# Two-layer encoder: mixed attention and gating, cross-attention, convolutional gated feed-forward

A Trainium2 kernel in Tile, and a series of changes to it. Each change is traced through the code, then its result is given.

The kernel keeps the residual `x` for 256 tokens in SBUF as two blocks of 128 and runs two layers of mixer, memory cross-attention and feed-forward on it. `wunit` loads a weight piece into a `raw` tile by DMA, and `split` turns it into a high part `h` (ScalarE copy) and a remainder `lo` (VectorE subtract). `mm_nat` and `mm_T` sum three products of these parts in PSUM, where `acc` takes two slots of two banks, `att` three banks and `fil` one. Norms, rotary embedding, softmax and the convolution run on ScalarE, VectorE and GpSimd between the matmuls. Tile derives waits from the tile accesses, and the number of slots of each tag bounds how many of its tiles are live together.

## The inputs

The reference program's inputs, by name, type and shape:

~~~text
x: float32 [1, 256, 1024]
mem: float32 [1, 256, 1024]
positions: int32 [1, 256]
mix_pre_g: float32 [2, 1024]
mix_post_g: float32 [2, 1024]
w_in: float32 [2, 1024, 1952]
mla_cq_g: float32 [2, 384]
mla_ckv_g: float32 [2, 256]
mla_w_uq: float32 [2, 384, 768]
mla_w_ukv: float32 [2, 256, 1024]
sgu_norm_g: float32 [2, 4, 64]
sgu_w_s: float32 [2, 4, 128, 128]
sgu_b_s: float32 [2, 4, 128]
diff_lam_q1: float32 [2, 32]
diff_lam_k1: float32 [2, 32]
diff_lam_q2: float32 [2, 32]
diff_lam_k2: float32 [2, 32]
diff_sub_g: float32 [2, 64]
w_mix_out: float32 [2, 1024, 1024]
mem_pre_g: float32 [2, 1024]
mem_post_g: float32 [2, 1024]
mem_kv_g: float32 [2, 1024]
mem_w_q: float32 [2, 1024, 1024]
mem_w_kv: float32 [2, 1024, 2048]
mem_w_o: float32 [2, 1024, 1024]
ffn_pre_g: float32 [2, 1024]
ffn_post_g: float32 [2, 1024]
ffn_w_up: float32 [2, 1024, 5632]
ffn_conv_w: float32 [2, 3, 5632]
ffn_conv_b: float32 [2, 5632]
ffn_w_down: float32 [2, 2816, 1024]
~~~

## The kernel

This version passes the check below.

~~~python
import math
from contextlib import ExitStack
import numpy as np
import concourse.bass as bass
import concourse.tile as tile
from concourse import mybir
from concourse.masks import make_identity
from concourse._compat import with_exitstack
F32 = mybir.dt.float32
F32R = mybir.dt.float32r
I32 = mybir.dt.int32
AF = mybir.ActivationFunctionType
ALU = mybir.AluOpType
AX = mybir.AxisListType
PSUM = bass.MemoryType.PSUM
P = 128
D = 1024
S = 256
NB = S // P
KD = D // P
DEPTH = 2
EPS = 1e-6
THETA = 500000.0
H_A, NOPE, ROPE, VA = 8, 64, 32, 64
DQA = NOPE + ROPE
Q_LORA, KV_LORA = 384, 256
G_S, GD_S = 4, 64
W_S = G_S * GD_S
H_C, QK_C, V_C, ROT_C = 4, 32, 64, 16
X_H, X_D = 4, 256
D_FF = 2816
NF = D_FF // P
UNIT = 1024
@with_exitstack
def encoder(ctx, tc, a, out):
    nc = tc.nc
    V, A_, G, T = nc.vector, nc.scalar, nc.gpsimd, nc.tensor
    const = ctx.enter_context(tc.tile_pool(name="const", bufs=1))
    wp = ctx.enter_context(tc.tile_pool(name="wp", bufs=1))
    act = ctx.enter_context(tc.tile_pool(name="act", bufs=1))
    sm = ctx.enter_context(tc.tile_pool(name="sm", bufs=1))
    pp = ctx.enter_context(tc.tile_pool(name="pp", bufs=1, space=PSUM))
    uid = [0]
    def nm(s):
        uid[0] += 1
        return f"{s}_{uid[0]}"
    def t4(dt=F32):
        return act.tile([P, UNIT], dt, tag="t4", bufs=12, name=nm("t4"))
    def t2(dt=F32):
        return act.tile([P, 512], dt, tag="t2", bufs=11, name=nm("t2"))
    def big():
        return act.tile([P, 2048], F32R, tag="big", bufs=6, name=nm("big"))
    def psum2():
        return pp.tile([P, 2, 512], F32, tag="acc", bufs=2, name=nm("acc"))
    def psum1(tag="att", bufs=3):
        return pp.tile([P, 512], F32, tag=tag, bufs=bufs, name=nm(tag))
    def small(n, tag, bufs=4):
        return sm.tile([P, n], F32, tag=tag, bufs=bufs, name=nm(tag))
    ident = const.tile([P, P], F32, name="ident")
    make_identity(nc, ident)
    nhalf = const.tile([P, 8], F32, name="nhalf")
    G.memset(nhalf, -0.5)
    x = const.tile([P, NB, D], F32, name="x")
    xin = a["x"].rearrange("o (b p) d -> p (o b) d", p=P)
    for b in range(NB):
        nc.sync.dma_start(x[:, b, :], xin[:, b, :])
    hTH = const.tile([P, KD, S], F32R, name="hTH")
    hTL = const.tile([P, KD, S], F32R, name="hTL")
    def split(h, lo, src):
        A_.activation(h, src, AF.Copy)
        V.tensor_tensor(lo, src, h.bitcast(F32), op=ALU.subtract)
    def bload(src, n, tag, bufs):
        t = sm.tile([P, n], F32, tag=tag, bufs=bufs, name=nm(tag))
        G.dma_start(t, src.partition_broadcast(P))
        return t
    def rstd_from(ss, n, dim, bufs=4):
        ms = small(n, "ms", bufs)
        V.tensor_scalar(ms, ss, 1.0 / dim, EPS, op0=ALU.mult, op1=ALU.add)
        r = small(n, "rstd", bufs)
        G.tensor_tensor(r, ms, nhalf[:, :n], op=ALU.pow)
        return r
    def rms_rows(src, junk, dim):
        ss = small(1, "ss")
        A_.activation(junk, src, AF.Square, accum_out=ss)
        return rstd_from(ss, 1, dim)
    def to_T(src, kt_n, dH, dL, b):
        for j in range(0, kt_n, 4):
            w = min(4, kt_n - j)
            ps = psum1()
            for i in range(w):
                T.transpose(ps[:, i * P:(i + 1) * P], src[:, (j + i) * P:(j + i + 1) * P], ident)
            pv = ps.rearrange("p (k t) -> p k t", t=P)[:, :w, :]
            split(dH[:, j:j + w, b * P:(b + 1) * P], dL[:, j:j + w, b * P:(b + 1) * P], pv)
    def prenorm(src, gB, dH, dL, b):
        h = t4()
        r = rms_rows(src, h, D)
        V.scalar_tensor_tensor(h, src, r, gB, op0=ALU.mult, op1=ALU.mult)
        to_T(h, KD, dH, dL, b)
    def postnorm(acc, gB, b):
        y = t4()
        src = acc.rearrange("p a n -> p (a n)")
        r = rms_rows(src, y, D)
        V.scalar_tensor_tensor(y, src, r, gB, op0=ALU.mult, op1=ALU.mult)
        V.tensor_tensor(x[:, b, :], x[:, b, :], y, op=ALU.add)
    def wunit(src, k, n, pre="", bufs=(3, 4, 4)):
        raw = wp.tile([P, UNIT], F32, tag=pre + "raw", bufs=bufs[0], name=nm(pre + "raw"))
        rv = raw[:, :k * n].rearrange("p (k n) -> p k n", n=n)
        nc.sync.dma_start(rv, src.rearrange("(k p) n -> p k n", p=P))
        h = wp.tile([P, UNIT], F32R, tag=pre + "wh", bufs=bufs[1], name=nm(pre + "wh"))
        lo = wp.tile([P, UNIT], F32R, tag=pre + "wl", bufs=bufs[2], name=nm(pre + "wl"))
        split(h[:, :k * n], lo[:, :k * n], raw[:, :k * n])
        return (h[:, :k * n].rearrange("p (k n) -> p k n", n=n),
                lo[:, :k * n].rearrange("p (k n) -> p k n", n=n))
    def mm_nat(outs, sH, sL, wHs, wLs, start, stop):
        for i, (o, w) in enumerate(zip(outs, wHs)):
            T.matmul(o, sH, w, start=start, stop=False)
        for o, w in zip(outs, wLs):
            T.matmul(o, sH, w, start=False, stop=False)
        for o, w in zip(outs, wHs):
            T.matmul(o, sL, w, start=False, stop=stop)
    def mm_T(o, wH, wL, sH, sL, start, stop):
        T.matmul(o, wH, sH, start=start, stop=False)
        T.matmul(o, wH, sL, start=False, stop=False)
        T.matmul(o, wL, sH, start=False, stop=stop)
    def blk(b):
        return slice(b * P, (b + 1) * P)
    def nat_chunk(w, c0, n, kper, acc, by_block=False):
        units = [(k, wunit(w[k * P:(k + kper) * P, c0:c0 + n], kper, n)) for k in range(0, KD, kper)]
        order = ([(b, u) for b in range(NB) for u in units] if by_block
                 else [(b, u) for u in units for b in range(NB)])
        for b, (k, (wH, wL)) in order:
            for i in range(kper):
                kt = k + i
                mm_nat([acc[:, b, :n]], hTH[:, kt, blk(b)], hTL[:, kt, blk(b)],
                       [wH[:, i, :]], [wL[:, i, :]], kt == 0, kt == KD - 1)
    def nat_full(w, kt_n, sget, accs, lag=2):
        units = {}
        for step in range(kt_n + lag):
            if step < kt_n:
                units[step] = wunit(w[step * P:(step + 1) * P, :], 1, D)
            for b, kt in ((0, step), (1, step - lag)):
                if 0 <= kt < kt_n:
                    wH, wL = units[kt]
                    sH, sL = sget(kt, b)
                    mm_nat([accs[b][:, 0, :], accs[b][:, 1, :]], sH, sL,
                           [wH[:, 0, :512], wH[:, 0, 512:]], [wL[:, 0, :512], wL[:, 0, 512:]],
                           kt == 0, kt == kt_n - 1)
    pos_i = sm.tile([P, NB], I32, name="pos_i")
    G.dma_start(pos_i, a["positions"].rearrange("o (b p) -> p (o b)", p=P))
    pos_f = sm.tile([P, NB], F32, name="pos_f")
    V.tensor_copy(pos_f, pos_i)
    invf = sm.tile([P, 16], F32, name="invf")
    for i in range(16):
        G.memset(invf[:, i:i + 1], float(np.float32(THETA ** (-2.0 * i / ROPE))))
    ang = sm.tile([P, NB, 16], F32, name="ang")
    for b in range(NB):
        V.tensor_scalar(ang[:, b, :], invf, pos_f[:, b:b + 1], None, op0=ALU.mult)
    kk = sm.tile([P, NB, 16], F32, name="kk")
    MAGIC = 12582912.0
    V.tensor_scalar(kk, ang, 1.0 / (2 * math.pi), MAGIC, op0=ALU.mult, op1=ALU.add)
    V.tensor_scalar(kk, kk, -MAGIC, None, op0=ALU.add)
    C1 = 6.28125
    C2 = 253.0 / 2 ** 17
    C3 = 2 * math.pi - C1 - C2
    for c in (C1, C2, C3):
        V.scalar_tensor_tensor(ang, kk, -c, ang, op0=ALU.mult, op1=ALU.add)
    V.tensor_scalar(ang, ang, 3.1415925, -3.1415925, op0=ALU.min, op1=ALU.max)
    sin1 = sm.tile([P, NB, 16], F32, name="sin1")
    A_.activation(sin1, ang, AF.Sin)
    V.scalar_tensor_tensor(ang, ang, -1.0, ang, op0=ALU.mult, op1=ALU.max)
    V.tensor_scalar(ang, ang, -1.0, math.pi / 2, op0=ALU.mult, op1=ALU.add)
    cos1 = sm.tile([P, NB, 16], F32, name="cos1")
    A_.activation(cos1, ang, AF.Sin)
    cosA = const.tile([P, NB, 32], F32, name="cosA")
    sinA = const.tile([P, NB, 32], F32, name="sinA")
    cosD = const.tile([P, NB, 16], F32, name="cosD")
    sinD = const.tile([P, NB, 16], F32, name="sinD")
    for c, s, n, st in ((cosA, sinA, 16, 1), (cosD, sinD, 8, 2)):
        V.tensor_copy(c[:, :, :n], cos1[:, :, ::st])
        V.tensor_copy(c[:, :, n:], cos1[:, :, ::st])
        V.tensor_scalar(s[:, :, :n], sin1[:, :, ::st], -1.0, None, op0=ALU.mult)
        V.tensor_copy(s[:, :, n:], sin1[:, :, ::st])
    def rope(out_v, src, n, rot, cs, sn):
        hf = rot // 2
        ta = sm.tile([P, 256], F32, tag="ropeA", bufs=2, name=nm("ropeA"))[:, :n * rot].rearrange("p (n r) -> p n r", r=rot)
        tb = sm.tile([P, 256], F32, tag="ropeB", bufs=2, name=nm("ropeB"))[:, :n * rot].rearrange("p (n r) -> p n r", r=rot)
        V.tensor_tensor(ta, src, cs.unsqueeze(1).broadcast_to([P, n, rot]), op=ALU.mult)
        V.tensor_tensor(tb[:, :, :hf], src[:, :, hf:], sn[:, :hf].unsqueeze(1).broadcast_to([P, n, hf]), op=ALU.mult)
        V.tensor_tensor(tb[:, :, hf:], src[:, :, :hf], sn[:, hf:].unsqueeze(1).broadcast_to([P, n, hf]), op=ALU.mult)
        V.tensor_tensor(out_v, ta, tb, op=ALU.add)
    lams = []
    for l in range(DEPTH):
        lam_init = 0.8 - 0.6 * math.exp(-0.3 * l)
        e = []
        for i in ("1", "2"):
            q = bload(a["diff_lam_q" + i][l], QK_C, "lamv", 4)
            k = bload(a["diff_lam_k" + i][l], QK_C, "lamv", 4)
            pr = small(QK_C, "lamp", 2)
            V.tensor_tensor(pr, q, k, op=ALU.mult)
            s_ = small(1, "lams", 2)
            V.tensor_reduce(s_, pr, axis=AX.X, op=ALU.add)
            ee = small(1, "lame", 4)
            A_.activation(ee, s_, AF.Exp)
            e.append(ee)
        nl = const.tile([P, 1], F32, name=nm("nlam"))
        V.tensor_tensor(nl, e[1], e[0], op=ALU.subtract)
        V.tensor_scalar(nl, nl, -lam_init, None, op0=ALU.add)
        lams.append((nl, lam_init))
    def mem_T(l):
        mTH, mTL = [big().rearrange("p (k t) -> p k t", t=S) for _ in range(2)]
        gB = bload(a["mem_kv_g"][l], D, "gB", 2)
        mem = a["mem"].rearrange("o (b p) d -> p (o b) d", p=P)
        for b in range(NB):
            m = t4()
            nc.sync.dma_start(m, mem[:, b, :])
            prenorm(m, gB, mTH, mTL, b)
        return mTH, mTL
    def mem_kv(l, mTH, mTL):
        w = a["mem_w_kv"][l]
        kcH, kcL = [big().rearrange("p (k t) -> p k t", t=S) for _ in range(2)]
        vcH, vcL = [big().rearrange("p (b n) -> p b n", b=NB) for _ in range(2)]
        for c in range(0, D, 256):
            us = [wunit(w[k * P:(k + 4) * P, c:c + 256], 4, 256) for k in (0, 4)]
            for m in range(2):
                ps = psum1("fil", 1)
                for kt in range(KD):
                    wH, wL = us[kt // 4]
                    mm_T(ps[:, :S], wH[:, kt % 4, blk(m)], wL[:, kt % 4, blk(m)],
                         mTH[:, kt, :], mTL[:, kt, :], kt == 0, kt == KD - 1)
                split(kcH[:, c // P + m, :], kcL[:, c // P + m, :], ps[:, :S])
        for c in range(0, D, 256):
            us = [wunit(w[k * P:(k + 4) * P, D + c:D + c + 256], 4, 256) for k in (0, 4)]
            for b in range(NB):
                ps = psum1("fil", 1)
                for kt in range(KD):
                    wH, wL = us[kt // 4]
                    mm_nat([ps[:, :256]], mTH[:, kt, blk(b)], mTL[:, kt, blk(b)],
                           [wH[:, kt % 4, :]], [wL[:, kt % 4, :]], kt == 0, kt == KD - 1)
                split(vcH[:, b, c:c + 256], vcL[:, b, c:c + 256], ps[:, :256])
        return kcH, kcL, vcH, vcL
    def softmax_exp(ps):
        nm_ = small(NB, "nmax", 6)
        sv = ps.rearrange("p (b k) -> p b k", b=NB)
        V.tensor_reduce(nm_, sv, axis=AX.X, op=ALU.max, negate=True)
        e = t2().rearrange("p (b k) -> p b k", b=NB)
        ssum = small(NB, "psum", 12)
        for b in range(NB):
            A_.activation(e[:, b, :], sv[:, b, :], AF.Exp, bias=nm_[:, b:b + 1],
                          accum_out=ssum[:, b:b + 1])
        return e, ssum
    def transpose_p(e):
        ps = psum1()
        pv = ps.rearrange("p (k b q) -> p k b q", k=NB, b=NB)
        for b in range(NB):
            for k in range(NB):
                T.transpose(pv[:, k, b, :], e[:, b, blk(k)], ident)
        return ps
    for l in range(DEPTH):
        nlam, lam_init = lams[l]
        w_in = a["w_in"][l]
        gB = bload(a["mix_pre_g"][l], D, "gB", 2)
        for b in range(NB):
            prenorm(x[:, b, :], gB, hTH, hTL, b)
        gcq = bload(a["mla_cq_g"][l], Q_LORA, "gcq", 1)
        gckv = bload(a["mla_ckv_g"][l], KV_LORA, "gckv", 1)
        gsgu = bload(a["sgu_norm_g"][l].rearrange("g c -> (g c)"), W_S, "gsgu", 1)
        gsub = bload(a["diff_sub_g"][l], V_C, "gsub", 1)
        gsc = small(V_C, "gsc", 1)
        V.tensor_scalar(gsc, gsub, 1.0 - lam_init, None, op0=ALU.mult)
        acc_cq = psum2()
        nat_chunk(w_in, 0, Q_LORA, 2, acc_cq, by_block=True)
        acc_kv = psum2()
        nat_chunk(w_in, Q_LORA, KV_LORA + ROPE, 2, acc_kv)
        cqTH, cqTL = [t4(F32R)[:, :3 * S].rearrange("p (k t) -> p k t", t=S) for _ in range(2)]
        ckTH, ckTL = [t2(F32R).rearrange("p (k t) -> p k t", t=S) for _ in range(2)]
        krs = []
        for b in range(NB):
            c = t2()[:, :Q_LORA]
            r = rms_rows(acc_cq[:, b, :Q_LORA], c, Q_LORA)
            V.scalar_tensor_tensor(c, acc_cq[:, b, :Q_LORA], r, gcq, op0=ALU.mult, op1=ALU.mult)
            to_T(c, 3, cqTH, cqTL, b)
        for b in range(NB):
            c = t2()[:, :KV_LORA]
            r = rms_rows(acc_kv[:, b, :KV_LORA], c, KV_LORA)
            V.scalar_tensor_tensor(c, acc_kv[:, b, :KV_LORA], r, gckv, op0=ALU.mult, op1=ALU.mult)
            to_T(c, 2, ckTH, ckTL, b)
            kr = small(ROPE, "kr", 2)
            rope(kr.unsqueeze(1), acc_kv[:, b, KV_LORA:KV_LORA + ROPE].unsqueeze(1), 1, ROPE, cosA[:, b, :], sinA[:, b, :])
            krs.append(kr)
        acc_d = psum2()
        nat_chunk(w_in, 1184, 512, 2, acc_d)
        dT = t4().rearrange("p (k t) -> p k t", t=S)
        for b in range(NB):
            dn = t2()
            A_.activation(dn, acc_d[:, b, :], AF.Copy)
            dv_ = dn.rearrange("p (n d) -> p n d", d=QK_C)
            rope(dv_[:, :, :ROT_C], acc_d[:, b, :].rearrange("p (n d) -> p n d", d=QK_C)[:, :, :ROT_C],
                 16, ROT_C, cosD[:, b, :], sinD[:, b, :])
            ps = psum1()
            for i in range(4):
                T.transpose(ps[:, blk(i)], dn[:, blk(i)], ident)
            pv = ps.rearrange("p (k t) -> p k t", t=P)
            A_.activation(dT[:, 0:2, blk(b)], pv[:, 0:2, :], AF.Copy, scale=QK_C ** -0.5)
            V.tensor_copy(dT[:, 2:4, blk(b)], pv[:, 2:4, :])
        acc_z = psum2()
        nat_chunk(w_in, 672, 512, 2, acc_z)
        zg = t4().rearrange("p (b n) -> p b n", b=NB)
        for b in range(NB):
            A_.activation(zg[:, b, :], acc_z[:, b, :], AF.Gelu_apprx_tanh)
        acc_v = psum2()
        nat_chunk(w_in, 1696, 256, 4, acc_v)
        dval = t2().rearrange("p (b n) -> p b n", b=NB)
        A_.activation(dval, acc_v[:, :, :256], AF.Copy)
        qT = [t4().rearrange("p (h t) -> p h t", t=S) for _ in range(2)]
        kT = [t4().rearrange("p (h t) -> p h t", t=S) for _ in range(2)]
        us = [wunit(a["mla_w_uq"][l][k * P:(k + 1) * P, :], 1, 768) for k in range(3)]
        for b in range(NB):
            acc = psum2()
            for k in range(3):
                wH, wL = us[k]
                mm_nat([acc[:, 0, :384], acc[:, 1, :384]], cqTH[:, k, blk(b)], cqTL[:, k, blk(b)],
                       [wH[:, 0, :384], wH[:, 0, 384:]], [wL[:, 0, :384], wL[:, 0, 384:]], k == 0, k == 2)
            qn = t4()[:, :768]
            for hh in range(2):
                sv = acc[:, hh, :384].rearrange("p (h d) -> p h d", d=DQA)
                dv_ = qn[:, hh * 384:(hh + 1) * 384].rearrange("p (h d) -> p h d", d=DQA)
                A_.activation(dv_[:, :, :NOPE], sv[:, :, :NOPE], AF.Copy)
                rope(dv_[:, :, NOPE:], sv[:, :, NOPE:], 4, ROPE, cosA[:, b, :], sinA[:, b, :])
            for hh in range(2):
                ps = psum1()
                for i in range(4):
                    T.transpose(ps[:DQA, blk(i)], qn[:, (hh * 4 + i) * DQA:(hh * 4 + i + 1) * DQA], ident)
                A_.activation(qT[hh][:DQA, :, blk(b)], ps[:DQA, :].rearrange("p (h t) -> p h t", t=P),
                              AF.Copy, scale=DQA ** -0.5)
        va = t4().rearrange("p (b h d) -> p b h d", b=NB, h=H_A)
        us = [wunit(a["mla_w_ukv"][l][k * P:(k + 1) * P, :], 1, D) for k in range(2)]
        for b in range(NB):
            acc = psum2()
            for k in range(2):
                wH, wL = us[k]
                mm_nat([acc[:, 0, :], acc[:, 1, :]], ckTH[:, k, blk(b)], ckTL[:, k, blk(b)],
                       [wH[:, 0, :512], wH[:, 0, 512:]], [wL[:, 0, :512], wL[:, 0, 512:]], k == 0, k == 1)
            av = acc.rearrange("p a (h d) -> p (a h) d", d=NOPE + VA)
            kn = t4()[:, :H_A * DQA].rearrange("p (h d) -> p h d", d=DQA)
            V.tensor_copy(kn[:, :, NOPE:], krs[b].unsqueeze(1).broadcast_to([P, H_A, ROPE]))
            A_.activation(kn[:, :, :NOPE], av[:, :, :NOPE], AF.Copy)
            V.tensor_copy(va[:, b, :, :], av[:, :, NOPE:])
            for hh in range(2):
                ps = psum1()
                for i in range(4):
                    T.transpose(ps[:DQA, blk(i)], kn[:, hh * 4 + i, :], ident)
                V.tensor_copy(kT[hh][:DQA, :, blk(b)], ps[:DQA, :].rearrange("p (h t) -> p h t", t=P))
        mix = [t4(), t4()]
        wsn = t2().rearrange("p (g s) -> p g s", g=G_S)
        G.dma_start(wsn, a["sgu_w_s"][l].rearrange("g t s -> t g s"))
        bsn = sm.tile([G_S, P], F32, tag="bsn", name=nm("bsn"))
        G.dma_start(bsn, a["sgu_b_s"][l])
        ps = psum1()
        for g in range(G_S):
            T.transpose(ps[:, blk(g)], wsn[:, g, :], ident)
        wsT = t2()
        A_.activation(wsT, ps, AF.Copy)
        ps = psum1()
        T.transpose(ps[:, :G_S], bsn, ident[:G_S, :G_S])
        bs = small(G_S, "bs", 1)
        V.tensor_copy(bs, ps[:, :G_S])
        vg = [zg[:, b, W_S:].rearrange("p (g c) -> p g c", c=GD_S) for b in range(NB)]
        vn = t2().rearrange("p (b n) -> p b n", b=NB)
        for b in range(NB):
            vb = vn[:, b, :].rearrange("p (g c) -> p g c", c=GD_S)
            mu = small(G_S, "mu", 2)
            V.tensor_reduce(mu, vg[b], axis=AX.X, op=ALU.add)
            V.tensor_scalar(mu, mu, 1.0 / GD_S, None, op0=ALU.mult)
            V.tensor_tensor(vb, vg[b], mu.unsqueeze(2).broadcast_to([P, G_S, GD_S]), op=ALU.subtract)
            sq = t2()[:, :W_S].rearrange("p (g c) -> p g c", c=GD_S)
            V.tensor_tensor(sq, vb, vb, op=ALU.mult)
            ss = small(G_S, "ssg", 2)
            V.tensor_reduce(ss, sq, axis=AX.X, op=ALU.add)
            r = rstd_from(ss, G_S, GD_S)
            V.tensor_tensor(vb, vb, r.unsqueeze(2).broadcast_to([P, G_S, GD_S]), op=ALU.mult)
            V.tensor_tensor(vn[:, b, :], vn[:, b, :], gsgu, op=ALU.mult)
        ps = psum1()
        pv = ps.rearrange("p (g b c) -> p g b c", g=G_S, b=NB)
        for g in range(G_S):
            T.matmul(pv[:, g, :, :], wsT[:, blk(g)], vn[:, :, g * GD_S:(g + 1) * GD_S], start=True, stop=True)
        for g in range(G_S):
            for b in range(NB):
                V.scalar_tensor_tensor(mix[b][:, 512 + g * GD_S:512 + (g + 1) * GD_S], pv[:, g, b, :], bs[:, g:g + 1],
                                       zg[:, b, g * GD_S:(g + 1) * GD_S], op0=ALU.add, op1=ALU.mult)
        pso = psum1()
        po = pso.rearrange("p (b h d) -> p b h d", b=NB, h=H_C)
        s0s = small(NB * H_C, "s0s", 2).rearrange("p (b h) -> p b h", b=NB)
        for h in range(H_C):
            es = []
            for c in range(2):
                g = 2 * h + c
                rows = slice((g % 4) * QK_C, (g % 4 + 1) * QK_C)
                ps = psum1()
                for b in range(NB):
                    T.matmul(ps[:, b * S:(b + 1) * S], dT[rows, g // 4, blk(b)], dT[rows, 2 + g // 4, :],
                             start=True, stop=True, tile_position=((g % 4) * QK_C, 0))
                es.append(softmax_exp(ps))
            (e0, s0), (e1, s1) = es
            V.tensor_copy(s0s[:, :, h], s0)
            cf = small(NB, "cf", 2)
            V.reciprocal(cf, s1)
            V.tensor_tensor(cf, cf, s0, op=ALU.mult)
            V.tensor_scalar(cf, cf, nlam, None, op0=ALU.mult)
            for b in range(NB):
                V.scalar_tensor_tensor(e0[:, b, :], e1[:, b, :], cf[:, b:b + 1], e0[:, b, :], op0=ALU.mult, op1=ALU.add)
            pt = transpose_p(e0)
            ptS = t2().rearrange("p (k q) -> p k q", k=NB)
            A_.activation(ptS, pt.rearrange("p (k q) -> p k q", k=NB), AF.Copy)
            for b in range(NB):
                for k in range(NB):
                    T.matmul(po[:, b, h, :], ptS[:, k, blk(b)], dval[:, k, h * V_C:(h + 1) * V_C],
                             start=(k == 0), stop=(k == NB - 1))
        V.reciprocal(s0s, s0s)
        oc = t2().rearrange("p (b h d) -> p b h d", b=NB, h=H_C)
        V.tensor_tensor(oc, po, s0s.unsqueeze(3).broadcast_to([P, NB, H_C, V_C]), op=ALU.mult)
        sq = t2().rearrange("p (b h d) -> p b h d", b=NB, h=H_C)
        V.tensor_tensor(sq, oc, oc, op=ALU.mult)
        ss = small(NB * H_C, "sso", 1)
        V.tensor_reduce(ss, sq.rearrange("p b h d -> p (b h) d"), axis=AX.X, op=ALU.add)
        r = rstd_from(ss, NB * H_C, V_C)
        for b in range(NB):
            ov = oc[:, b, :, :]
            V.tensor_tensor(ov, ov, r[:, b * H_C:(b + 1) * H_C].unsqueeze(2).broadcast_to([P, H_C, V_C]), op=ALU.mult)
            V.tensor_tensor(mix[b][:, 768:].rearrange("p (h d) -> p h d", d=V_C), ov,
                            gsc.unsqueeze(1).broadcast_to([P, H_C, V_C]), op=ALU.mult)
        for hh in range(2):
            pso = psum1()
            po = pso.rearrange("p (b h d) -> p b h d", b=NB, h=4)
            s0s = small(NB * 4, "s0s", 2).rearrange("p (b h) -> p b h", b=NB)
            for i in range(4):
                ps = psum1()
                for b in range(NB):
                    T.matmul(ps[:, b * S:(b + 1) * S], qT[hh][:DQA, i, blk(b)], kT[hh][:DQA, i, :], start=True, stop=True)
                e0, s0 = softmax_exp(ps)
                V.tensor_copy(s0s[:, :, i], s0)
                pt = transpose_p(e0)
                ptS = t2().rearrange("p (k q) -> p k q", k=NB)
                A_.activation(ptS, pt.rearrange("p (k q) -> p k q", k=NB), AF.Copy)
                for b in range(NB):
                    for k in range(NB):
                        T.matmul(po[:, b, i, :], ptS[:, k, blk(b)], va[:, k, hh * 4 + i, :],
                                 start=(k == 0), stop=(k == NB - 1))
            V.reciprocal(s0s, s0s)
            for b in range(NB):
                V.tensor_tensor(mix[b][:, hh * 256:(hh + 1) * 256].rearrange("p (h d) -> p h d", d=VA), po[:, b, :, :],
                                s0s[:, b, :].unsqueeze(2).broadcast_to([P, 4, VA]), op=ALU.mult)
        for b in range(NB):
            to_T(mix[b], KD, hTH, hTL, b)
        gB = bload(a["mix_post_g"][l], D, "gB", 2)
        accs = [psum2(), psum2()]
        nat_full(a["w_mix_out"][l], KD, lambda kt, b: (hTH[:, kt, blk(b)], hTL[:, kt, blk(b)]), accs)
        for b in range(NB):
            postnorm(accs[b], gB, b)
        gB = bload(a["mem_pre_g"][l], D, "gB", 2)
        for b in range(NB):
            prenorm(x[:, b, :], gB, hTH, hTL, b)
        mTH, mTL = mem_T(l)
        kcH, kcL, vcH, vcL = mem_kv(l, mTH, mTL)
        qcH = [t4(F32R).rearrange("p (k t) -> p k t", t=S) for _ in range(2)]
        qcL = [t4(F32R).rearrange("p (k t) -> p k t", t=S) for _ in range(2)]
        w = a["mem_w_q"][l]
        for c in range(0, D, 256):
            us = [wunit(w[k * P:(k + 4) * P, c:c + 256], 4, 256) for k in (0, 4)]
            acc = psum2()
            for m in range(2):
                for kt in range(KD):
                    wH, wL = us[kt // 4]
                    mm_T(acc[:, m, :S], wH[:, kt % 4, blk(m)], wL[:, kt % 4, blk(m)],
                         hTH[:, kt, :], hTL[:, kt, :], kt == 0, kt == KD - 1)
                dt_ = c // P + m
                q32 = t2()[:, :S]
                A_.activation(q32, acc[:, m, :S], AF.Copy, scale=X_D ** -0.5)
                split(qcH[dt_ // 4][:, dt_ % 4, :], qcL[dt_ // 4][:, dt_ % 4, :], q32)
        xo = [t4(), t4()]
        for h in range(X_H):
            ps = psum1()
            for b in range(NB):
                for i in range(2):
                    dt_ = 2 * h + i
                    qh, ql = qcH[dt_ // 4][:, dt_ % 4, blk(b)], qcL[dt_ // 4][:, dt_ % 4, blk(b)]
                    mm_nat([ps[:, b * S:(b + 1) * S]], qh, ql, [kcH[:, dt_, :]], [kcL[:, dt_, :]], i == 0, i == 1)
            e0, s0 = softmax_exp(ps)
            pt = transpose_p(e0)
            pH = t2(F32R).rearrange("p (k q) -> p k q", k=NB)
            pL = t2(F32R).rearrange("p (k q) -> p k q", k=NB)
            split(pH, pL, pt.rearrange("p (k q) -> p k q", k=NB))
            pso = psum1()
            for b in range(NB):
                for k in range(NB):
                    mm_nat([pso[:, b * X_D:(b + 1) * X_D]], pH[:, k, blk(b)], pL[:, k, blk(b)],
                           [vcH[:, k, h * X_D:(h + 1) * X_D]], [vcL[:, k, h * X_D:(h + 1) * X_D]], k == 0, k == NB - 1)
            rs = small(NB, "rs", 2)
            V.reciprocal(rs, s0)
            for b in range(NB):
                A_.activation(xo[b][:, h * X_D:(h + 1) * X_D], pso[:, b * X_D:(b + 1) * X_D], AF.Copy, scale=rs[:, b:b + 1])
        for b in range(NB):
            to_T(xo[b], KD, hTH, hTL, b)
        gB = bload(a["mem_post_g"][l], D, "gB", 2)
        accs = [psum2(), psum2()]
        nat_full(a["mem_w_o"][l], KD, lambda kt, b: (hTH[:, kt, blk(b)], hTL[:, kt, blk(b)]), accs)
        for b in range(NB):
            postnorm(accs[b], gB, b)
        gB = bload(a["ffn_pre_g"][l], D, "gB", 2)
        for b in range(NB):
            prenorm(x[:, b, :], gB, hTH, hTL, b)
        cwn = t2()[:2 * NF, :].rearrange("f (c p) -> f c p", c=4)
        G.dma_start(cwn[:, 0:3, :], a["ffn_conv_w"][l].rearrange("c (f p) -> f c p", p=P))
        G.dma_start(cwn[:, 3, :], a["ffn_conv_b"][l].rearrange("(f p) -> f p", p=P))
        ps = psum1()
        for i in range(4):
            T.transpose(ps[:, i * 2 * NF:(i + 1) * 2 * NF], cwn[:, i, :], ident[:2 * NF, :2 * NF])
        cw = sm.tile([P, 4, 2 * NF], F32, tag="cw", name=nm("cw"))
        V.tensor_copy(cw, ps[:, :8 * NF].rearrange("p (c f) -> p c f", c=4))
        w = a["ffn_w_up"][l]
        guH, guL = [], []
        for j in range(0, NF, 2):
            if j % 8 == 0:
                guH.append(big().rearrange("p (k t) -> p k t", t=S))
                guL.append(big().rearrange("p (k t) -> p k t", t=S))
            acc = psum2()
            for s_ in range(2):
                us = [wunit(w[k * P:(k + 4) * P, s_ * D_FF + j * P:s_ * D_FF + (j + 2) * P], 4, 256) for k in (0, 4)]
                for m in range(2):
                    for kt in range(KD):
                        wH, wL = us[kt // 4]
                        mm_T(acc[:, s_, m * S:(m + 1) * S], wH[:, kt % 4, blk(m)], wL[:, kt % 4, blk(m)],
                             hTH[:, kt, :], hTL[:, kt, :], kt == 0, kt == KD - 1)
            gu = []
            for s_ in range(2):
                cv = t2().rearrange("p (k t) -> p k t", t=S)
                for m in range(2):
                    f = s_ * NF + j + m
                    src = acc[:, s_, m * S:(m + 1) * S]
                    A_.activation(cv[:, m, :], src, AF.Identity, bias=cw[:, 3, f:f + 1], scale=cw[:, 1, f:f + 1])
                    V.scalar_tensor_tensor(cv[:, m, 1:], src[:, :S - 1], cw[:, 0, f:f + 1], cv[:, m, 1:], op0=ALU.mult, op1=ALU.add)
                    V.scalar_tensor_tensor(cv[:, m, :S - 1], src[:, 1:], cw[:, 2, f:f + 1], cv[:, m, :S - 1], op0=ALU.mult, op1=ALU.add)
                gu.append(cv)
            A_.activation(gu[0], gu[0], AF.Gelu_apprx_tanh)
            V.tensor_tensor(gu[0], gu[0], gu[1], op=ALU.mult)
            split(guH[j // 8][:, j % 8:j % 8 + 2, :], guL[j // 8][:, j % 8:j % 8 + 2, :], gu[0])
        gB = bload(a["ffn_post_g"][l], D, "gB", 2)
        accs = [psum2(), psum2()]
        nat_full(a["ffn_w_down"][l], NF,
                 lambda kt, b: (guH[kt // 8][:, kt % 8, blk(b)], guL[kt // 8][:, kt % 8, blk(b)]), accs)
        for b in range(NB):
            postnorm(accs[b], gB, b)
    ov = out.rearrange("o (b p) d -> p (o b) d", p=P)
    for b in range(NB):
        nc.sync.dma_start(ov[:, b, :], x[:, b, :])
_INS = ["x", "mem", "positions", "mix_pre_g", "mix_post_g", "w_in", "mla_cq_g", "mla_ckv_g", "mla_w_uq",
        "mla_w_ukv", "sgu_norm_g", "sgu_w_s", "sgu_b_s", "diff_lam_q1", "diff_lam_k1", "diff_lam_q2",
        "diff_lam_k2", "diff_sub_g", "w_mix_out", "mem_pre_g", "mem_post_g", "mem_kv_g", "mem_w_q",
        "mem_w_kv", "mem_w_o", "ffn_pre_g", "ffn_post_g", "ffn_w_up", "ffn_conv_w", "ffn_conv_b", "ffn_w_down"]
def kernel(**inputs):
    import concourse.bacc as bacc
    from concourse.bass_utils import run_bass_kernel_spmd
    nc = bacc.Bacc("TRN2", target_bir_lowering=False, num_devices=1)
    arrays, args = {}, {}
    for name in _INS:
        v = np.ascontiguousarray(inputs[name])
        arrays[f"in_{name}"] = v
        args[name] = nc.dram_tensor(f"in_{name}", v.shape, mybir.dt.from_np(v.dtype), kind="ExternalInput").ap()
    out = nc.dram_tensor("out_0", (1, S, D), F32, kind="ExternalOutput").ap()
    with tile.TileContext(nc) as tc:
        encoder(tc, args, out)
    r = run_bass_kernel_spmd(nc, [arrays], core_ids=[0])
    return r.results[0]["out_0"]
~~~

## The check

Each version is built for the chip and then run in the instruction-level simulator with its race detector on. The run must end, and the outputs must be finite and agree with the reference within bounds. A version can fail by a data race (a PSUM bank conflict among them), a semaphore race, a deadlock, NaN or inf, wrong values, a read of memory that it has not written, or a refusal by the build. The simulator fills memory that was never written with NaN and refuses most reads of bytes that still belong to an earlier tile. Tile gives a tile its slot at its first write; tiles of one tag take their slots in the order in which the code first writes them, while other ready work may be reordered; a deadlock over slots is found when the kernel is built.

## Change 1, to the kernel above

~~~diff
--- before.py
+++ after.py
@@ -7,7 +7,7 @@
 from concourse.masks import make_identity
 from concourse._compat import with_exitstack
 F32 = mybir.dt.float32
-F32R = mybir.dt.float32r
+F32R = mybir.dt.float32
 I32 = mybir.dt.int32
 AF = mybir.ActivationFunctionType
 ALU = mybir.AluOpType
@@ -68,7 +68,7 @@
     hTL = const.tile([P, KD, S], F32R, name="hTL")
     def split(h, lo, src):
         A_.activation(h, src, AF.Copy)
-        V.tensor_tensor(lo, src, h.bitcast(F32), op=ALU.subtract)
+        V.tensor_tensor(lo, src, h, op=ALU.subtract)
     def bload(src, n, tag, bufs):
         t = sm.tile([P, n], F32, tag=tag, bufs=bufs, name=nm(tag))
         G.dma_start(t, src.partition_broadcast(P))
@@ -113,15 +113,9 @@
                 lo[:, :k * n].rearrange("p (k n) -> p k n", n=n))
     def mm_nat(outs, sH, sL, wHs, wLs, start, stop):
         for i, (o, w) in enumerate(zip(outs, wHs)):
-            T.matmul(o, sH, w, start=start, stop=False)
-        for o, w in zip(outs, wLs):
-            T.matmul(o, sH, w, start=False, stop=False)
-        for o, w in zip(outs, wHs):
-            T.matmul(o, sL, w, start=False, stop=stop)
+            T.matmul(o, sH, w, start=start, stop=stop)
     def mm_T(o, wH, wL, sH, sL, start, stop):
-        T.matmul(o, wH, sH, start=start, stop=False)
-        T.matmul(o, wH, sL, start=False, stop=False)
-        T.matmul(o, wL, sH, start=False, stop=stop)
+        T.matmul(o, wH, sH, start=start, stop=stop)
     def blk(b):
         return slice(b * P, (b + 1) * P)
     def nat_chunk(w, c0, n, kper, acc, by_block=False):
~~~

The change makes `F32R` an alias of `float32`, drops the bitcast in `split`, and reduces `mm_nat` and `mm_T` to one matmul of the `h` operands, leaving the `lo` tiles unread. Two things are to be checked: whether `h` carries all of `src` that the dropped products supplied, and whether slots of the `wl` tag are still released when no matmul reads them.

In `split`, `A_.activation(h, src, AF.Copy)` now writes a float32 tile from a float32 source. ScalarE computes in fp32 internally, as the Trainium skill's ScalarE page states, so `h` holds all of `src` and the subtract leaves `lo` at zero. Every operand of `mm_nat` and `mm_T` comes from `split`: through `to_T`, through `wunit`, or from the direct calls for `kcH`, `vcH`, `qcH`, `pH` and `guH`. Each dropped product had a zero factor. The remaining matmul carries both `start` and `stop`, so the first of a group still overwrites and the later ones add.

A `lo` tile from `wunit` has one accessor, the subtract that writes it. Tile releases a tile once all its accessors are done, so a `wl` slot returns after that subtract. A `raw` slot returns after the two reads in `split`. The largest demand on `wh` is the `by_block=True` call, with 8 / 2 = 4 units that stay live into block 1's pass, and `wh` has four slots. `nat_full` with `lag=2` and the `mla_w_uq` list need three each.

Verdict: it passes the check.

Result: the version passed the check.

## Change 2, to the kernel above

~~~diff
--- before.py
+++ after.py
@@ -7,7 +7,7 @@
 from concourse.masks import make_identity
 from concourse._compat import with_exitstack
 F32 = mybir.dt.float32
-F32R = mybir.dt.float32r
+F32R = mybir.dt.float32
 I32 = mybir.dt.int32
 AF = mybir.ActivationFunctionType
 ALU = mybir.AluOpType
@@ -68,7 +68,7 @@
     hTL = const.tile([P, KD, S], F32R, name="hTL")
     def split(h, lo, src):
         A_.activation(h, src, AF.Copy)
-        V.tensor_tensor(lo, src, h.bitcast(F32), op=ALU.subtract)
+        V.tensor_tensor(lo, src, h, op=ALU.subtract)
     def bload(src, n, tag, bufs):
         t = sm.tile([P, n], F32, tag=tag, bufs=bufs, name=nm(tag))
         G.dma_start(t, src.partition_broadcast(P))
@@ -102,7 +102,7 @@
         r = rms_rows(src, y, D)
         V.scalar_tensor_tensor(y, src, r, gB, op0=ALU.mult, op1=ALU.mult)
         V.tensor_tensor(x[:, b, :], x[:, b, :], y, op=ALU.add)
-    def wunit(src, k, n, pre="", bufs=(3, 4, 4)):
+    def wunit(src, k, n, pre="", bufs=(4, 3, 3)):
         raw = wp.tile([P, UNIT], F32, tag=pre + "raw", bufs=bufs[0], name=nm(pre + "raw"))
         rv = raw[:, :k * n].rearrange("p (k n) -> p k n", n=n)
         nc.sync.dma_start(rv, src.rearrange("(k p) n -> p k n", p=P))
~~~

The change makes `F32R` an alias of `float32`, drops the bitcast in `split`, keeps the three-matmul products, and gives `wunit` four `raw` slots and three each of `wh` and `wl`. Two things are to be checked: whether the four units of the `by_block=True` call to `nat_chunk` can obtain their slots, and whether the three products still sum correctly with `float32` operands.

The call `nat_chunk(w_in, 0, Q_LORA, 2, acc_cq, by_block=True)` builds `units` for k = 0, 2, 4 and 6, so `wunit` runs four times. `order` then lists block 0 with units 0 to 3, and after that block 1 with units 0 to 3. Each `wh` tile is read in both passes, so its slot returns only after block 1 has used that unit.

Units 0, 1 and 2 take the three `wh` slots. Unit 3's `A_.activation(h, src, AF.Copy)` waits for unit 0's slot, which waits for block 1's matmul on unit 0. In the program order of the matmuls, that one stands behind block 0's matmuls on unit 3, which need the tile still without a slot. The circle is closed. Unit 3's `raw` stays held, and three `raw` tiles of the next `nat_chunk` fill the other slots. `wl` is also short with three, but its subtract reads `h`, so `wh` is met first.

The arithmetic is sound: `h` equals `src`, `lo` is zero, and only the first matmul of a group has `start`. The build still stops at the slots.

Verdict: it deadlocks.

Result: the version deadlocked.

~~~text
DeadlockException: Deadlock detected!
Tile wh_52_254 (needed by I-256, InstActivation from kernel.py::70) is waiting for a slot of tag 'wh' of pool 'wp' (bufs=3); all of that tag's slots are held by wh_43_236, wh_46_242, wh_49_248.
Tile raw_64_325 (needed by I-326, InstDMACopy from kernel.py::108) is waiting for a slot of tag 'raw' of pool 'wp' (bufs=4); all of that tag's slots are held by raw_51_252, raw_55_307, raw_58_313, raw_61_319.
Tile gB_362_1519 (needed by I-1520, InstDMACopy from kernel.py::74) is waiting for a slot of tag 'gB' of pool 'sm' (bufs=2); all of that tag's slots are held by gB_312_1305, gB_347_1471.
Tile gcq_839_4812 (needed by I-4813, InstDMACopy from kernel.py::74) is waiting for a slot of tag 'gcq' of pool 'sm' (bufs=1); all of that tag's slots are held by gcq_36_223.
[cut]
~~~

## Change 3, on top of change 1

~~~diff
--- before.py
+++ after.py
@@ -47,7 +47,7 @@
     def t4(dt=F32):
         return act.tile([P, UNIT], dt, tag="t4", bufs=12, name=nm("t4"))
     def t2(dt=F32):
-        return act.tile([P, 512], dt, tag="t2", bufs=11, name=nm("t2"))
+        return act.tile([P, 512], dt, tag="t2", bufs=12, name=nm("t2"))
     def big():
         return act.tile([P, 2048], F32R, tag="big", bufs=6, name=nm("big"))
     def psum2():
@@ -102,7 +102,7 @@
         r = rms_rows(src, y, D)
         V.scalar_tensor_tensor(y, src, r, gB, op0=ALU.mult, op1=ALU.mult)
         V.tensor_tensor(x[:, b, :], x[:, b, :], y, op=ALU.add)
-    def wunit(src, k, n, pre="", bufs=(3, 4, 4)):
+    def wunit(src, k, n, pre="", bufs=(4, 3, 3)):
         raw = wp.tile([P, UNIT], F32, tag=pre + "raw", bufs=bufs[0], name=nm(pre + "raw"))
         rv = raw[:, :k * n].rearrange("p (k n) -> p k n", n=n)
         nc.sync.dma_start(rv, src.rearrange("(k p) n -> p k n", p=P))
~~~

The change raises the `t2` tag from 11 slots to 12 and gives `wunit` four `raw` slots and three each of `wh` and `wl`. Two things are to be checked: whether all pools together fit the usable SBUF bytes per partition, and whether the `by_block=True` call to `nat_chunk`, which makes four units before its first matmul, can get a `wh` slot for each.

A `t2` slot is 512 float32 values, 2 KiB per partition, and a `wp` slot is 4 KiB. `act` takes 12 × 4 + 12 × 2 + 6 × 8 = 120 KiB, and `wp` takes (4 + 3 + 3) × 4 = 40 KiB. `const` stays under 26 KiB, with 24 of them in `x`, `hTH` and `hTL`, and `sm` adds 20.3 KiB. The sum is under 207 KiB, inside the roughly 208 KiB that the Trainium skill's SBUF page gives as usable.

In the `by_block=True` call `kper` is 2 and `KD` is 8, so `units` holds four results of `wunit`. `order` sends block 0 through all four before block 1 begins, and block 1 reads every `wh` tile again. Units 0 to 2 hold the three `wh` slots. The activation that writes unit 3's `wh` needs one of them back. The first to return is unit 0's, after block 1's matmul on unit 0, and that matmul stands in program order behind block 0's matmuls on unit 3. These wait for unit 3's `wh`, so nothing in the circle can move. `wl` is no obstacle, because no matmul reads it.

Verdict: it deadlocks.

Result: the version deadlocked.

~~~text
DeadlockException: Deadlock detected!
Tile wh_52_254 (needed by I-256, InstActivation from kernel.py::70) is waiting for a slot of tag 'wh' of pool 'wp' (bufs=3); all of that tag's slots are held by wh_43_236, wh_46_242, wh_49_248.
Tile raw_64_293 (needed by I-294, InstDMACopy from kernel.py::108) is waiting for a slot of tag 'raw' of pool 'wp' (bufs=4); all of that tag's slots are held by raw_51_252, raw_55_275, raw_58_281, raw_61_287.
Tile gB_362_1255 (needed by I-1256, InstDMACopy from kernel.py::74) is waiting for a slot of tag 'gB' of pool 'sm' (bufs=2); all of that tag's slots are held by gB_312_1105, gB_347_1207.
Tile gcq_839_3156 (needed by I-3157, InstDMACopy from kernel.py::74) is waiting for a slot of tag 'gcq' of pool 'sm' (bufs=1); all of that tag's slots are held by gcq_36_223.
[cut]
~~~
